# A change to a kernel

A Trainium2 kernel in raw Bass. Each change is traced through the code before it is run; then its result is given, and at the end why.

## The inputs

From the reference program:

~~~python
D_MODEL = 1024
BATCH = 1
SEQ = 2048
DEPTH = 1
CHUNK = 64
N_MIXERS = 4
HEAD_DIM = 64
N_HEADS = D_MODEL // HEAD_DIM
MIX_WIDTH = N_HEADS * HEAD_DIM
A_KV_HEADS = 2
A_WINDOW = 128
A_WINDOW_CHUNKS = A_WINDOW // CHUNK
B_QBLOCK = 128
C_KERNEL = 31
C_CHANNELS = MIX_WIDTH
D_PREV_CHUNKS = 8
D_BAND = D_PREV_CHUNKS + 1
D_MAX_REL = 128
D_REL_SIZE = (CHUNK - 1) + D_MAX_REL + 1
N_MEM = 256
MEM_HEADS = 4
MEM_WIDTH = MEM_HEADS * HEAD_DIM
BRANCH_WIDTH = MIX_WIDTH + MEM_WIDTH
EPS = 1e-6
NEG = -1e30
A_IN = N_HEADS * HEAD_DIM + 2 * A_KV_HEADS * HEAD_DIM
B_IN = 3 * MIX_WIDTH + N_HEADS
C_IN = 2 * C_CHANNELS
D_IN = 3 * MIX_WIDTH
MIXER_IN = (A_IN, B_IN, C_IN, D_IN)
kernel_name = 'hybrid_streaming_encoder_block'
_drawn_inputs = setup_inputs
def setup_inputs(seed: int = 0) -> dict:
    key = jax.random.key(seed)
    ks = jax.random.split(key, 26)
    f32 = jnp.float32
    def nrm(k, shape, scale):
        return jax.random.normal(k, shape, f32) * scale
    def gain(k, shape):
        return 1.0 + 0.1 * jax.random.normal(k, shape, f32)
    nA, nB, nC, nD = (len(range(m, DEPTH, N_MIXERS)) for m in range(N_MIXERS))
    def cols(m):
        return MIXER_IN[m] + MEM_WIDTH + BRANCH_WIDTH
    return {
        'x': nrm(ks[0], (BATCH, SEQ, D_MODEL), 1.0),
        'mem': nrm(ks[1], (BATCH, N_MEM, D_MODEL), 1.0),
        'norm_g': gain(ks[2], (DEPTH, D_MODEL)),
        'mem_q_norm_g': gain(ks[3], (DEPTH, HEAD_DIM)),
        'w_out': nrm(ks[4], (DEPTH, BRANCH_WIDTH, D_MODEL), BRANCH_WIDTH ** -0.5),
        'a_w_in': nrm(ks[5], (nA, D_MODEL, cols(0)), D_MODEL ** -0.5),
        'a_q_norm_g': gain(ks[6], (nA, HEAD_DIM)),
        'a_k_norm_g': gain(ks[7], (nA, HEAD_DIM)),
        'a_sink': nrm(ks[8], (nA, N_HEADS), 0.5),
        'b_w_in': nrm(ks[9], (nB, D_MODEL, cols(1)), D_MODEL ** -0.5),
        'b_f_bias': 1.0 + 0.5 * jax.random.normal(ks[10], (nB, N_HEADS), f32),
        'b_q_norm_g': gain(ks[11], (nB, HEAD_DIM)),
        'b_k_norm_g': gain(ks[12], (nB, HEAD_DIM)),
        'c_w_in': nrm(ks[13], (nC, D_MODEL, cols(2)), D_MODEL ** -0.5),
        'c_pw_bias': nrm(ks[14], (nC, 2 * C_CHANNELS), 0.02),
        'c_dw_w': nrm(ks[15], (nC, C_KERNEL, C_CHANNELS), C_KERNEL ** -0.5),
        'c_dw_bias': nrm(ks[16], (nC, C_CHANNELS), 0.02),
        'c_ln_g': gain(ks[17], (nC, C_CHANNELS)),
        'c_ln_b': nrm(ks[18], (nC, C_CHANNELS), 0.02),
        'd_w_in': nrm(ks[19], (nD, D_MODEL, cols(3)), D_MODEL ** -0.5),
        'd_q_norm_g': gain(ks[20], (nD, HEAD_DIM)),
        'd_k_norm_g': gain(ks[21], (nD, HEAD_DIM)),
        'd_rel_bias': nrm(ks[22], (nD, N_HEADS, D_REL_SIZE), 0.5),
        'mem_norm_g': gain(ks[23], (D_MODEL,)),
        'mem_w_kv': nrm(ks[24], (D_MODEL, 2 * MEM_WIDTH), D_MODEL ** -0.5),
        'mem_k_norm_g': gain(ks[25], (HEAD_DIM,)),
    }
def setup_inputs(seed=0):
    import zlib
    import numpy as np
    out = dict(_drawn_inputs(seed))
    spreads = {}
    factors = {'mem_q_norm_g': 8.0,
     'a_q_norm_g': 4.417,
     'a_k_norm_g': 4.775,
     'a_sink': 64.0,
     'mem_norm_g': 8.0,
     'mem_k_norm_g': 8.0}
    for name, (base, spread) in spreads.items():
        noise = np.random.default_rng([zlib.crc32(name.encode()), seed]).standard_normal(out[name].shape)
        drawn = base * np.exp(spread * noise) if base else spread * noise
        out[name] = __import__('jax').numpy.asarray(drawn.astype(out[name].dtype))
    for name, factor in factors.items():
        out[name] = (out[name] * factor).astype(out[name].dtype)
    return out
~~~

## The kernel

This version passes the check below. Parts that the changes do not touch are left out, as marked.

~~~python
from contextlib import ExitStack
import concourse.bass as bass
from concourse import mybir
F32 = mybir.dt.float32
F32R = mybir.dt.float32r
BF16 = mybir.dt.bfloat16
ALU = mybir.AluOpType
ACT = mybir.ActivationFunctionType
AX = mybir.AxisListType
P = 128
D_MODEL, SEQ, N_MEM = 1024, 2048, 256
HD = 64
CHUNK = 64
N_HEADS, KV_HEADS, MEM_HEADS = 16, 2, 4
EPS = 1e-6
BLOCK = 512
BLOCKS = SEQ // BLOCK
TILES = BLOCK // P
KT = D_MODEL // P
YT = (N_HEADS + MEM_HEADS) // 2
PAIRS = N_HEADS // 2
CPB = BLOCK // CHUNK
BIG = 3.0e38
A_KV, A_Q0, A_Q1 = 0, 8, 16
G_0, G_1, G_2 = 24, 28, 36
O_0, O_1 = 44, 54
STEPS = 64
LEAD = 3
WRING = 4
YRING = 3
UNITS = STEPS // 2
A_ENDS = (7, 15, 23)
G_ENDS = {27: (0, 2), 35: (2, 4), 43: (6, 4)}
O_ENDS = {53: 0, 63: 1}
FINALS = (*A_ENDS, *G_ENDS, *O_ENDS)
PRO_CHUNKS = KT
MEM_UNITS = 8
WIN_UNITS = 16
N_UNITS = MEM_UNITS + WIN_UNITS
T_LAG, PV_LAG = 2, 3
MEM_START, WIN_START, WIN_SPAN = 4 * 13, 4 * 28, 59
SLOTS = {}
# ... lines 43 to 46 left out
def stage(q, lag):
    if q not in SLOTS:
        return []
    first, units, i = SLOTS[q]
    return [first + i - lag] if 0 <= i - lag < units else []
def outputs_of(q):
    return [u for u in stage(q, PV_LAG) if u in PV_UNITS]
MEM_UNIT = ((0, 0), (1, 0), (1, 1), (0, 1), (2, 0), (3, 0), (3, 1), (2, 1))
PT_SLOT = [(0, 1, 2, 1)[u % 4] if u < MEM_UNITS else u % 2 for u in range(N_UNITS)]
PV_UNITS = [u for u in range(N_UNITS) if u >= MEM_UNITS or u % 2 == 1]
MEM_PVS = MEM_UNITS // 2
TP_AT = {(23, 1): ("r", 0, 0)}
# ... lines 59 to 61 left out
        TP_AT[divmod(q + 1 if outputs_of(q - 2) else q, 4)] = ("q", s, t)
for q in SLOTS:
    for u in stage(q, T_LAG):
        TP_AT[divmod(q + 1, 4)] = ("p", u, 0)
TP_ORDER = sorted(TP_AT)
TP_INDEX = {key: i for i, key in enumerate(TP_ORDER)}
TP_OF = {TP_AT[key]: TP_INDEX[key] for key in TP_ORDER}
TP_HI = {}
for key in TP_ORDER:
    if TP_AT[key][0] == "p":
        TP_HI[key] = len(TP_HI)
PRO_TP = 2
TURNS = sorted([(4 * n + t, "tp") for n, t in TP_AT] + [(q + 2, "y") for q in SLOTS if outputs_of(q)])
TURN_OF = {turn: i for i, turn in enumerate(TURNS)}
BANKS = 3
assert len(TURNS) % BANKS == 0 and len({q for q, _ in TURNS}) == len(TURNS)
X_SPLIT = {46 + 2 * k: k for k in range(KT)}
X_SQUARE = {2: 0, 3: 1, 4: 2, 5: 3}
V_EVEN = 21
Y_GATE = {38: 0, 39: 1, **{42 + k: k for k in range(2, YT)}}
def banks(n):
    return sum(2 if e == 27 else 4 for e in FINALS if e <= n)
def bank_free(n, t):
    return {A_KV: ("o_done", t - 3), A_Q0: ("u_raw", t + 1), A_Q1: ("u_raw", 4 + t + 1), G_0: ("u_raw", 8 + t + 1),
            G_1: ("g_raw", t + 1) if t < 2 else ("u_raw", 8 + t + 1), G_2: ("g_raw", 2 + t + 1),
            O_0: ("g_raw", 6 + t + 1), O_1: ("o_done", t + 1)}[n]
POOL_LO = range(32, 48)
class Count:
    def __init__(self, sem, per, base):
        self.sem, self.per, self.base = sem, per, base
    def at(self, turn, n):
        return turn * self.per + (self.base + n)
def encoder_layer(nc, x, xT, mem, memT, w_in, w_gate0, w_out, w_kv, norm_gains, gains, sink, ident_d, alibi, out):
    ctx = ExitStack()
    with ctx:
        def sb(name, shape, dt=F32):
            return ctx.enter_context(nc.sbuf_tensor(name, shape, dt))
        def count(name, per, base):
            return Count(ctx.enter_context(nc.semaphore(name)), per, base)
# ... lines 101 to 104 left out
        gx = sb("gx", [P, 2, KT])
        u_tok = sb("u_tok", [P, TILES, 512])
        tmp = sb("tmp", [P, 2, 512])
        qT = sb("qT", [P, CPB, 8, CHUNK])
        kTo = sb("kT_odd", [P, TILES, P])
        kTe = sb("kT_even", [P, TILES + 1, 2, CHUNK])
        vO = sb("v_odd", [P, TILES, KV_HEADS, 2 * HD], F32R)
        vE = sb("v_even", [P, TILES + 1, KV_HEADS, 2 * HD], F32R)
        mk = sb("mk", [P, MEM_HEADS, 2, N_MEM], F32R)
        mv = sb("mv", [P, 2, MEM_HEADS, 2 * HD], F32R)
        ps = sb("p_score", [P, 3, 512])
        pT = sb("pT", [P, 3, 2, 512], F32R)
        y = sb("y", [P, YT, BLOCK])
        gate = sb("gate", [P, YT, BLOCK])
# ... lines 119 to 123 left out
        gn = sb("gn", [P, 4])
# ... lines 125 to 141 left out
        acc = [ctx.enter_context(nc.psum_tensor(f"acc{i}", [P, 512], F32)) for i in range(TILES)]
        turn = [ctx.enter_context(nc.psum_tensor(f"turn{i}", [P, 512], F32)) for i in range(BANKS)]
        sc = ctx.enter_context(nc.psum_tensor("sc", [P, 512], F32))
# ... lines 145 to 157 left out
        x_lo = count("x_lo", KT, 2 * KT)
        x_sq = count("x_sq", 4, 2)
        x_var = count("x_var", 4, 2)
        x_r = count("x_r", 4, 2)
        r_diag = count("r_diag", 1, 0)
        u_raw = count("u_raw", 12, 2)
        u_sq = count("u_sq", 12, 2)
        u_ss = count("u_ss", 12, 2)
        u_var = count("u_var", 12, 2)
        u_r = count("u_r", 12, 2)
        u_n = count("u_n", 12, 2)
        v_hi = count("v_hi", 4, 2)
        v_lo = count("v_lo", 4, 2)
        v_even = count("v_even", 1, 0)
        halo = count("halo", 1, 1)
        tp_full = count("tp_full", len(TP_ORDER), PRO_TP)
        tp_hi = count("tp_hi", len(TP_HI), 0)
        mk_hi = count("mk_hi", 0, 2)
        mq_hi = count("mq_hi", TILES, 0)
        tp_free = count("tp_free", len(TP_ORDER), PRO_TP)
        sc_full = count("sc_full", N_UNITS, 0)
        sc_neg = count("sc_neg", N_UNITS, 0)
        sk_arg = count("sk_arg", WIN_UNITS, 0)
        p_exp = count("p_exp", N_UNITS, 0)
        d_sum = count("d_sum", WIN_UNITS, 0)
        p_rinv = count("p_rinv", N_UNITS, 0)
        p_norm = count("p_norm", N_UNITS, 0)
        y_full = count("y_full", len(PV_UNITS), 0)
        y_half = count("y_half", len(PV_UNITS), 0)
        y_free = count("y_free", len(PV_UNITS), 0)
        g_raw = count("g_raw", YT, 0)
        g_th = count("g_th", YT, 0)
        g_done = count("g_done", YT, 0)
        y_prod = count("y_prod", YT, 0)
        y_hi = count("y_hi", 2 * YT, 0)
        y_lo = count("y_lo", 2 * YT, 0)
        res_full = count("res_full", 32, 0)
        o_done = count("o_done", 8, 4)
        stored = count("stored", 128, 64)
        gx_full = count("gx_full", 0, 16)
        bias_set = count("bias_set", 0, 4)
        const = count("const", 0, 64)
        ready = count("ready", 0, 0)
        def step_over(b, n):
            if n in FINALS or n == -1:
                return acc_done, acc_done.at(b, banks(n))
            return step_done, step_done.at(b, sum(m not in FINALS for m in range(n + 1)))
        def lo_done(b, c):
            turns, c = divmod(c, STEPS)
            who = w_lo_pool if c in POOL_LO else w_lo
            return who, who.at(b, turns * who.per + sum((m in POOL_LO) == (c in POOL_LO) for m in range(c + 1)))
        def tp_bank(key):
            return turn[TURN_OF[4 * key[0] + key[1], "tp"] % BANKS]
        Y_TURNS = [i for i, (_, kind) in enumerate(TURNS) if kind == "y"]
        def y_bank(u):
            return turn[Y_TURNS[PV_UNITS.index(u)] % BANKS]
        def bank_read(b, i):
            if i < BANKS:
                return tp_free, tp_free.at(b, 0)
            q, kind = TURNS[i - BANKS]
            who = tp_free if kind == "tp" else y_free
            return who, who.at(b, sum(k == kind for _, k in TURNS[:i - BANKS + 1]))
        block = ctx.enter_context(nc.Block())
        def w_unit(u):
            if u < 12:
                return w_in[u // 4, :, (u % 4) * 1024:(u % 4 + 1) * 1024]
            if u < 14:
                return w_gate0[:, (u - 12) * 1024:(u - 11) * 1024]
            if u < 22:
                return w_in[3 + (u - 14) // 4, :, ((u - 14) % 4) * 1024:((u - 14) % 4 + 1) * 1024]
            return w_out[(u - 22) // 5, :, ((u - 22) % 5) * 1024:((u - 22) % 5 + 1) * 1024]
        slope_dist = rbc[:, 0:PAIRS + 2 * P]
        def x_tok(t):
            return y[:, 2 * t:2 * t + 2, :].rearrange("p a b -> p (a b)")
        def mem_tok(t):
            return (u_tok[:, 2:4, :], y[:, 8:10, :])[t].rearrange("p a b -> p (a b)")
        def mem_feat(k):
            return (xraw[:, k // 2, :] if k < 4 else gate[:, 6 + k // 2, :])[:, (k % 2) * 256:(k % 2 + 1) * 256]
        def kv_unit(u):
            return raw[:, u, :] if u < 2 else res[:, 2 * (u - 2):2 * (u - 1), :].rearrange("p a b -> p (a b)")
        def kv_chunk(c):
            return kv_unit(c // 2)[:, (c % 2) * 512:(c % 2 + 1) * 512]
        def kv_landed(c):
            return raw_full[c // 2] if c < 4 else kv_full[c // 2 - 2]
        mq = ys[:, 0:2].rearrange("p a b n -> p (a b) n")
        def head_pair(bank, a, cols):
            return bank[64 * a:64 * a + 64, cols].rearrange("p (k t) -> p k t", k=2)
        y_lows = xraw[:, 0, :]
        def heads(ap):
            return ap.rearrange("p (h d) -> p h d", d=HD)
        def raw_chunk(c):
            return raw[:, (c // 2) % 2, (c % 2) * 512:(c % 2 + 1) * 512]
        @block.sync
        def _(sp):
            def load(dst, src, signal):
                sp.dma_start(dst, src).then_inc(signal.sem, 16)
# ... lines 254 to 306 left out
        def _(pool):
            pool.memset(zeros[:], 0.0).then_inc(ready.sem, 1)
            pool.memset(half[:], -0.5).then_inc(ready.sem, 1)
            pool.memset(kTe[:, 0, 1, :], 0.0).then_inc(ready.sem, 1)
            pool.memset(ones[:], 1.0).then_inc(ready.sem, 1)
            pool.sem_inc(stored.sem, 64)
            pool.sem_inc(o_done.sem, 4)
            def power(out_, in_):
                return pool.tensor_tensor(out_, in_, half[:, 0:in_.shape[1]], ALU.pow)
            def x_power(col, val):
                pool.wait_ge(x_var.sem, val)
                power(xr[:, col:col + 1], xvar[:, col:col + 1]).then_inc(x_r.sem, 1)
            pool.wait_ge(ready.sem, 4)
            x_power(4, 1)
            x_power(5, 2)
            for t in range(2):
                pool.wait_ge(u_var.sem, t + 1)
                power(ur[:, t, 0:4], uvar[:, t, 0:4]).then_inc(u_r.sem, 1)
            pool.wait_ge(const.sem, 64)
            for table, which in ((0, 0), (1, 1), (2, 0)):
                pool.tensor_tensor(bias[:, table],
                                   slope_dist[:, PAIRS + which * P:PAIRS + (which + 1) * P].unsqueeze(1).to_broadcast(
                                       [P, PAIRS, P]),
                                   slope_dist[:, 0:PAIRS].unsqueeze(2).to_broadcast([P, PAIRS, P]),
                                   ALU.mult).then_inc(bias_set.sem, 1)
            pool.wait_ge(bias_set.sem, 3)
            pool.memset(bias[:, 2, :, CHUNK:], -1e30).then_inc(bias_set.sem, 1)
            with pool.Fori(0, BLOCKS) as b:
                for n in range(STEPS):
                    for t in range(4):
                        for u in stage(4 * n + t, 1):
                            pool.wait_ge(p_rinv.sem, p_rinv.at(b, u + 1))
                            segs = 2 if u < MEM_UNITS else 4
                            pv = ps[:, u % 3, :].rearrange("p (s k) -> p s k", s=segs)
                            pool.tensor_tensor(pv, pv, rinv[:, u % 3, 0:segs].unsqueeze(2).to_broadcast(
                                [P, segs, 512 // segs]), ALU.mult).then_inc(p_norm.sem, 1)
                        if t == 0 and n + LEAD in POOL_LO:
                            c = n + LEAD
                            pool.wait_ge(w_hi.sem, w_hi.at(b, c + 1))
                            pool.tensor_tensor(ws[:, c % WRING, 1, :], raw_chunk(c), ws[:, c % WRING, 0, :].bitcast(F32),
                                               ALU.subtract).then_inc(w_lo_pool.sem, 1)
                    for s, e in enumerate(A_ENDS):
                        if n in (e + 1, e + 2):
                            for t in (2 * (n - e - 1), 2 * (n - e - 1) + 1):
                                pool.wait_ge(u_var.sem, u_var.at(b, 4 * s + t + 1))
                                power(ur[:, t, :], uvar[:, t, :]).then_inc(u_r.sem, 1)
                    if n in X_SQUARE:
                        k = X_SQUARE[n]
                        x_power(k, x_var.at(b, k + 1))
                    if n in Y_GATE:
                        k = Y_GATE[n]
                        pool.wait_ge(y_free.sem, y_free.at(b, MEM_PVS if k < 2 else len(PV_UNITS)))
                        pool.wait_ge(g_done.sem, g_done.at(b, k + 1))
                        pool.tensor_tensor(y[:, k, :], y[:, k, :], gate[:, k, :], ALU.mult).then_inc(y_prod.sem, 1)
        @block.scalar
        def _(act):
            def hi_of_chunk(c, src, landed, how_many, over):
                act.wait_ge(landed.sem, how_many)
                if over is not None:
                    act.wait_ge(over[0].sem, over[1])
                act.activation(ws[:, c % WRING, 0, :], src, ACT.Copy).then_inc(w_hi.sem, 1)
            def x_square(col, src, landed, how_many, before):
                act.wait_ge(landed.sem, how_many)
                if before is not None:
                    act.wait_ge(x_sq.sem, before)
                act.activation(tmp[:].rearrange("p a b -> p (a b)"), src, ACT.Square, scale=D_MODEL ** -0.5,
                               accum_out=xss[:, col:col + 1]).then_inc(x_sq.sem, 1)
            def x_hi_part(k, cols, src, g, wait, value):
                act.wait_ge(wait.sem, value)
                return act.activation(xnT[:, 0, k, cols], src, ACT.Copy, scale=gx[:, g, k:k + 1])
            def kv_hi(c):
                over = None if c < 4 else (acc_done, 2) if c == 7 else (step_done, c - 3)
                hi_of_chunk(c, kv_chunk(c), kv_landed(c), 16, over)
            act.wait_ge(gx_full.sem, 16)
            for c in range(4):
                for k in (2 * c, 2 * c + 1):
                    x_hi_part(k, slice(0, 256), mem_feat(k), 1, memT_full[c], 16).then_inc(x_hi.sem, 1)
                kv_hi(c)
            for t in range(2):
# ... lines 386 to 389 left out
            for t in range(2):
                act.wait_ge(acc_done.sem, t + 1)
                act.activation(u_tok[:, t, 0:256], acc[t][:, 0:256], ACT.Copy, scale=xr[:, 4 + t:5 + t]).then_inc(u_raw.sem, 1)
                act.wait_ge(u_raw.sem, t + 1)
                act.activation(tmp[:, t, 0:256], u_tok[:, t, 0:256], ACT.Square, scale=HD ** -0.5).then_inc(u_sq.sem, 1)
            kv_hi(6)
            kv_hi(7)
            for k in range(KT):
                if k % 2 == 0:
                    over = (acc_done, 4) if k == 6 else (step_done, 4 + k // 2)
                    act.wait_ge(over[0].sem, over[1])
                x_hi_part(k, slice(0, 512), gate[:, k, :], 0, xT_full[k // 2], 16).then_inc(x_hi.sem, 1)
                if k < LEAD:
                    hi_of_chunk(k, raw_chunk(k), raw_full[k // 2], 32, (step_done, k + 4))
                if k == 0:
                    for t in range(2):
                        act.wait_ge(acc_done.sem, 3 + t)
                        act.activation(mv[:, t, :, 0:HD], heads(acc[2 + t][:, 0:256]), ACT.Copy,
                                       scale=xr[:, 4 + t:5 + t]).then_inc(v_hi.sem, 1)
            for t in range(2):
                act.wait_ge(tp_full.sem, t + 1)
                act.wait_ge(const.sem, 64)
                for a in range(2):
                    for half_ in range(2):
                        last = act.activation(mk[64 * half_:64 * half_ + 64, a::2, 0, t * P:(t + 1) * P],
                                              head_pair(turn[t], a, slice(0, 256)), ACT.Copy,
                                              scale=gn[64 * a:64 * a + 64, 3:4])
                last.then_inc(mk_hi.sem, 1)
            def exponentials(b, u):
                r = u % 3
                segs = 2 if u < MEM_UNITS else 4
                w = 512 // segs
                act.wait_ge(sc_neg.sem, sc_neg.at(b, u + 1))
                for s in range(segs):
                    last = act.activation(ps[:, r, s * w:(s + 1) * w], ps[:, r, s * w:(s + 1) * w], ACT.Exp,
                                          bias=nmax[:, r, s:s + 1], scale=-1.0, accum_out=den[:, r, s:s + 1])
                if u >= MEM_UNITS:
                    act.wait_ge(sk_arg.sem, sk_arg.at(b, u - MEM_UNITS + 1))
                    last = act.activation(esk[:, r, :], dsk[:, r, :], ACT.Exp)
                last.then_inc(p_exp.sem, 1)
            def y_low(b, u):
                index = PV_UNITS.index(u)
                yb = y_bank(u)
                act.wait_ge(y_full.sem, y_full.at(b, index + 1))
                if index > 0:
                    act.wait_ge(y_free.sem, y_free.at(b, index if u < MEM_UNITS else max(MEM_PVS, index - 1)))
                if u < MEM_UNITS:
                    for hp in range(2):
                        last = act.activation(y_lows[64 * hp:64 * hp + 64, 0:256],
                                              yb[64:128, hp * 256:(hp + 1) * 256], ACT.Copy)
                else:
                    g = (u - MEM_UNITS) % 2
                    last = act.activation(y_lows[64 * g:64 * g + 64, :], yb[64:128, :], ACT.Copy)
                last.then_inc(y_half.sem, 1)
            with act.Fori(0, BLOCKS) as b:
                for n in range(STEPS):
# ... lines 446 to 459 left out
                    for t in range(4):
# ... lines 461 to 463 left out
                        if key in TP_HI:
                            i = TP_AT[key][1]
                            act.wait_ge(tp_full.sem, tp_full.at(b, TP_INDEX[key] + 1))
                            act.activation(pT[:, PT_SLOT[i], 0, :], tp_bank(key)[:], ACT.Copy).then_inc(tp_hi.sem, 1)
                        if key in TP_AT and TP_AT[key][:2] == ("q", 0):
                            tile = TP_AT[key][2]
# ... lines 470 to 478 left out
                        for s, e in enumerate(A_ENDS):
                            if n in (e + 1, e + 2) and t % 2 == 0:
                                tile = 2 * (n - e - 1) + t // 2
                                if s == 0:
                                    act.activation(vO[:, tile, :, 0:HD], heads(u_tok[:, tile, P:2 * P]),
                                                   ACT.Copy).then_inc(v_hi.sem, 1)
                                act.wait_ge(u_ss.sem, u_ss.at(b, 4 * s + tile - 1))
                                act.activation(tmp[:, tile % 2, :], u_tok[:, tile, :], ACT.Square,
                                               scale=HD ** -0.5).then_inc(u_sq.sem, 1)
                        if n - 1 in G_ENDS and t < G_ENDS[n - 1][1]:
                            k = G_ENDS[n - 1][0] + t
# ... lines 490 to 492 left out
                        if n in A_ENDS:
# ... lines 494 to 497 left out
                            act.activation(u_tok[:, t, :], acc[t][:], ACT.Copy,
                                           scale=xr[:, t:t + 1]).then_inc(u_raw.sem, 1)
                    if O_0 - 2 <= n < STEPS - 2:
                        i = n + 2 - O_0
                        over = step_over(b, n - 1)
                        act.wait_ge(y_prod.sem, y_prod.at(b, min(i, YT - 1) + 1))
                        act.wait_ge(over[0].sem, over[1])
                        act.activation(ys[:, i % YRING, 0, :], y[:, i % YT, :], ACT.Copy).then_inc(y_hi.sem, 1)
                    if n in A_ENDS:
                        act.wait_ge(u_raw.sem, u_raw.at(b, 4 * A_ENDS.index(n) + 4))
        @block.vector
        def _(dve):
            def lo_of_chunk(c, src, val):
                dve.wait_ge(w_hi.sem, val)
                dve.tensor_tensor(ws[:, c % WRING, 1, :], src, ws[:, c % WRING, 0, :].bitcast(F32),
                                  ALU.subtract).then_inc(w_lo.sem, 1)
            def x_mean(col, val):
                dve.wait_ge(x_sq.sem, val)
                dve.tensor_scalar(xvar[:, col:col + 1], xss[:, col:col + 1], EPS, None, ALU.add).then_inc(x_var.sem, 1)
            def x_lo_part(k, cols, src, g, val):
                dve.wait_ge(x_hi.sem, val)
                dve.scalar_tensor_tensor(out=xnT[:, 1, k, cols], in0=src, scalar=gx[:, g, k:k + 1],
                                         in1=xnT[:, 0, k, cols].bitcast(F32), op0=ALU.mult,
                                         op1=ALU.subtract).then_inc(x_lo.sem, 1)
            def head_squares(t, heads, sq_val, ss_val):
                dve.wait_ge(u_sq.sem, sq_val)
                dve.tensor_reduce(uss[:, t, 0:heads], tmp[:, t % 2, 0:heads * HD].rearrange("p (h d) -> p h d", d=HD),
                                  AX.X, ALU.add).then_inc(u_ss.sem, 1)
                dve.wait_ge(u_ss.sem, ss_val)
                dve.tensor_scalar(uvar[:, t, 0:heads], uss[:, t, 0:heads], EPS, None, ALU.add).then_inc(u_var.sem, 1)
            def scale_heads(t, h0, h1):
                v = u_tok[:, t, h0 * HD:h1 * HD].rearrange("p (h d) -> p h d", d=HD)
                return dve.tensor_tensor(v, v, ur[:, t, h0:h1].unsqueeze(2).to_broadcast([P, h1 - h0, HD]), ALU.mult)
            def kv_lo(c):
                lo_of_chunk(c, kv_chunk(c), c + 1)
            for c in range(4):
                for k in (2 * c, 2 * c + 1):
                    x_lo_part(k, slice(0, 256), mem_feat(k), 1, k + 1)
                kv_lo(c)
            for t in range(2):
# ... lines 538 to 541 left out
            dve.wait_ge(ready.sem, 4)
            dve.tensor_scalar(nsnk[:], snk[:], -1.0, None, ALU.mult).then_inc(ready.sem, 1)
            dve.tensor_scalar(gn[:, 0:2], gn[:, 0:2], HD ** -0.5, None, ALU.mult).then_inc(ready.sem, 1)
            dve.tensor_copy(vE[64:128, 0, :, :].rearrange("p a b -> p (a b)"), zeros[64:128, :].to_broadcast([64, 256])).then_inc(halo.sem, 1)
            dve.wait_ge(ready.sem, 6)
            for t in range(2):
                head_squares(t, 4, t + 1, t + 1)
            kv_lo(6)
            kv_lo(7)
            for t in range(2):
                dve.wait_ge(u_r.sem, t + 1)
                scale_heads(t, 0, 4).then_inc(u_n.sem, 1)
            for k in range(KT):
                x_lo_part(k, slice(0, 512), gate[:, k, :], 0, KT + k + 1)
                if k < LEAD:
                    lo_of_chunk(k, raw_chunk(k), PRO_CHUNKS + k + 1)
                if k == 0:
                    for t in range(2):
                        dve.wait_ge(v_hi.sem, t + 1)
                        dve.scalar_tensor_tensor(out=mv[:, t, :, HD:], in0=heads(acc[2 + t][:, 0:256]),
                                                 scalar=xr[:, 4 + t:5 + t], in1=mv[:, t, :, 0:HD].bitcast(F32), op0=ALU.mult,
                                                 op1=ALU.subtract).then_inc(v_lo.sem, 1)
            for t in range(2):
                dve.wait_ge(mk_hi.sem, t + 1)
                for a in range(2):
                    for half_ in range(2):
                        h = slice(64 * half_, 64 * half_ + 64)
                        last = dve.scalar_tensor_tensor(out=mk[h, a::2, 1, t * P:(t + 1) * P],
                                                        in0=head_pair(turn[t], a, slice(0, 256)), scalar=gn[h, 3:4],
                                                        in1=mk[h, a::2, 0, t * P:(t + 1) * P].bitcast(F32),
                                                        op0=ALU.mult, op1=ALU.subtract)
                last.then_inc(tp_free.sem, 1)
            def scores(b, u):
                r = u % 3
                if u < MEM_UNITS:
                    for s in range(2):
                        last = dve.tensor_tensor_reduce(
                            ps[:, r, s * 256:(s + 1) * 256], sc[:, s * 256:(s + 1) * 256],
                            zeros[:].to_broadcast([P, 256]), -1.0, BIG,
                            ALU.add, ALU.min, nmax[:, r, s:s + 1])
                    last.then_inc(sc_neg.sem, 1)
                    return
                c, g = (u - MEM_UNITS) // 2, (u - MEM_UNITS) % 2
                table = 2 if c == 0 else c % 2
                for s in range(4):
                    pair = 4 * g + s
                    last = dve.tensor_tensor_reduce(
                        ps[:, r, s * P:(s + 1) * P], sc[:, s * P:(s + 1) * P], bias[:, table, pair, :], -1.0,
                        nsnk[:, pair:pair + 1], ALU.add, ALU.min, nmax[:, r, s:s + 1])
                last.then_inc(sc_neg.sem, 1)
                dve.wait_ge(sc_neg.sem, sc_neg.at(b, u + 1))
                dve.tensor_tensor(dsk[:, r, :], nmax[:, r, :], nsnk[:, 4 * g:4 * g + 4],
                                  ALU.subtract).then_inc(sk_arg.sem, 1)
            def denominators(b, u):
                r = u % 3
                segs = 2 if u < MEM_UNITS else 4
                dve.wait_ge(p_exp.sem, p_exp.at(b, u + 1))
                if u >= MEM_UNITS:
                    dve.tensor_tensor(dtot[:, r, :], den[:, r, :], esk[:, r, :], ALU.add).then_inc(d_sum.sem, 1)
                    dve.wait_ge(d_sum.sem, d_sum.at(b, u - MEM_UNITS + 1))
                total = den if u < MEM_UNITS else dtot
                dve.reciprocal(rinv[:, r, 0:segs], total[:, r, 0:segs]).then_inc(p_rinv.sem, 1)
            def tp_event(b, n, place):
# ... lines 605 to 609 left out
                if kind == "p":
                    dve.wait_ge(tp_hi.sem, tp_hi.at(b, TP_HI[key] + 1))
                    dve.tensor_tensor(pT[:, PT_SLOT[s], 1, :], bank[:], pT[:, PT_SLOT[s], 0, :].bitcast(F32),
                                      ALU.subtract).then_inc(tp_free.sem, 1)
                    return
                if (kind, s) == ("q", 0):
# ... lines 616 to 618 left out
                if kind == "r":
                    dve.tensor_scalar(rbc[:], bank[:], 0.5, None, ALU.mult).then_inc(tp_free.sem, 1)
                elif s == 0:
                    if t == TILES - 1:
# ... lines 623 to 625 left out
                    for a in range(2):
                        last = dve.scalar_tensor_tensor(out=mq[64:128, a::2, t * P:(t + 1) * P],
                                                        in0=head_pair(bank, a, slice(P, 3 * P)), scalar=gn[0:64, 1:2],
                                                        in1=mq[0:64, a::2, t * P:(t + 1) * P].bitcast(F32),
                                                        op0=ALU.mult, op1=ALU.subtract)
                    last.then_inc(tp_free.sem, 1)
                else:
                    j0 = 4 * (s - 1)
                    for cc in range(2):
                        last = dve.tensor_scalar(qT[:, 2 * t + cc, j0:j0 + 4, :],
                                                 bank[:].rearrange("p (j c q) -> p j c q", c=2, q=CHUNK)[:, :, cc, :],
                                                 gn[:, 0:1], None, ALU.mult)
                    last.then_inc(tp_free.sem, 1)
            def y_out(b, u):
                yb = y_bank(u)
                dve.wait_ge(y_half.sem, y_half.at(b, PV_UNITS.index(u) + 1))
                if u < MEM_UNITS:
                    t, a = min(MEM_UNIT[u - 1], MEM_UNIT[u])
                    for hp in range(2):
                        h = slice(64 * hp, 64 * hp + 64)
                        last = dve.tensor_tensor(y[h, a, t * P:(t + 2) * P], yb[0:64, hp * 256:(hp + 1) * 256],
                                                 y_lows[h, 0:256], ALU.add)
                else:
                    c, g = (u - MEM_UNITS) // 2, (u - MEM_UNITS) % 2
                    h = slice(64 * g, 64 * g + 64)
                    last = dve.tensor_tensor(y[h, 2:10, c * CHUNK:(c + 1) * CHUNK],
                                             yb[0:64, :].rearrange("p (j q) -> p j q", q=CHUNK),
                                             y_lows[h, :].rearrange("p (j q) -> p j q", q=CHUNK), ALU.add)
                last.then_inc(y_free.sem, 1)
            def place(b, n, t):
                q = 4 * n + t
                scored = stage(q, 0)
                for u in scored:
                    if u == MEM_UNITS:
                        dve.wait_ge(bias_set.sem, 4)
                    dve.wait_ge(sc_full.sem, sc_full.at(b, u + 1))
                for u in stage(q, 1):
                    denominators(b, u)
                if scored and stage(q, 1):
                    scores(b, scored.pop())
                for u in outputs_of(q - 3):
                    y_out(b, u)
                tp_event(b, n, t)
                if t == 0 and n + LEAD not in POOL_LO:
                    lo_of_chunk(n + LEAD, raw_chunk(n + LEAD), w_hi.at(b, n + LEAD + 1))
                for u in scored:
                    scores(b, u)
                accumulator(b, n, t)
                if n - 2 in G_ENDS and t < G_ENDS[n - 2][1]:
                    k = G_ENDS[n - 2][0] + t
                    dve.wait_ge(g_th.sem, g_th.at(b, k + 1))
                    dve.scalar_tensor_tensor(out=gate[:, k, :], in0=u_tok[:, t, :] if k >= 2 else tmp[:, t, :],
                                             scalar=1.0, in1=gate[:, k, :], op0=ALU.add,
                                             op1=ALU.mult).then_inc(g_done.sem, 1)
            def accumulator(b, n, t):
                if n in G_ENDS and t >= 4 - G_ENDS[n][1]:
                    k0, kn = G_ENDS[n]
                    i = t - (4 - kn)
                    dve.wait_ge(acc_done.sem, acc_done.at(b, 12 + k0 + i + 1))
                    dve.tensor_tensor(gate[:, k0 + i, :], acc[i][:], rbc[:], ALU.mult).then_inc(g_raw.sem, 1)
                if n in O_ENDS:
                    o = O_ENDS[n]
                    if t == 0:
                        dve.wait_ge(res_full.sem, res_full.at(b, 16 * (o + 1)))
                    dve.wait_ge(acc_done.sem, acc_done.at(b, 22 + 4 * o + t + 1))
                    dve.tensor_tensor(res[:, t, :], acc[t][:], res[:, t, :], ALU.add).then_inc(o_done.sem, 1)
            def head_norms(b, n, half_):
                for s, e in enumerate(A_ENDS):
                    if n in (e + 1, e + 2):
                        t = 2 * (n - e - 1) + half_
                        head_squares(t, 8, u_sq.at(b, 4 * s + t + 1), u_ss.at(b, 4 * s + t + 1))
                        if s == 0:
                            dve.wait_ge(v_hi.sem, v_hi.at(b, t + 1))
                            dve.tensor_tensor(vO[:, t, :, HD:], heads(u_tok[:, t, P:2 * P]),
                                              vO[:, t, :, 0:HD].bitcast(F32), ALU.subtract).then_inc(v_lo.sem, 1)
                    if n in (e + 2, e + 3):
                        t = 2 * (n - e - 2) + half_
                        dve.wait_ge(u_r.sem, u_r.at(b, 4 * s + t + 1))
                        if s == 0:
# ... lines 705 to 708 left out
            with dve.Fori(0, BLOCKS) as b:
                for n in range(STEPS):
                    if n == 22:
                        dve.wait_ge(x_r.sem, x_r.at(b, 0))
                        for t in range(TILES):
                            last = dve.tensor_scalar(tmp[:, 0, t * P:(t + 1) * P], ident[:], xr[:, t:t + 1], None,
                                                     ALU.mult)
                        last.then_inc(r_diag.sem, 1)
# ... lines 717 to 719 left out
                    if n == V_EVEN:
                        dve.wait_ge(v_lo.sem, v_lo.at(b, TILES))
                        dve.wait_ge(halo.sem, halo.at(b, 0))
                        dve.tensor_copy(vE[0:64, 0:TILES].rearrange("p t a d -> p (t a d)"),
# ... lines 724 to 735 left out
                    if O_0 - 2 <= n < STEPS - 2:
                        i = n + 2 - O_0
                        dve.wait_ge(y_hi.sem, y_hi.at(b, i + 1))
                        dve.tensor_tensor(ys[:, i % YRING, 1, :], y[:, i % YT, :], ys[:, i % YRING, 0, :].bitcast(F32),
                                          ALU.subtract).then_inc(y_lo.sem, 1)
                    if n == 48:
                        dve.wait_ge(y_full.sem, y_full.at(b, len(PV_UNITS)))
# ... lines 743 to 746 left out
        def _(pe):
            PASSES = ((0, 0), (0, 1), (1, 0))
            for c in range(PRO_CHUNKS):
# ... lines 750 to 752 left out
                for t in range(2):
                    bank = acc[t if c < 4 else 2 + t][:, 0:256]
                    for kk in range(2):
                        k = 2 * (c % 4) + kk
                        for i, (a, w) in enumerate(PASSES):
                            last = pe.matmul(bank, xnT[:, a, k, t * P:(t + 1) * P],
                                             ws[:, c % WRING, w, kk * 256:(kk + 1) * 256],
                                             start=(k == 0 and i == 0), stop=(k == KT - 1 and i == 2))
                    if c % 4 == 3:
                        last.then_inc(acc_done.sem, 1)
                if c % 4 < 3:
                    last.then_inc(step_done.sem, 1)
            pe.wait_ge(const.sem, 64)
            for t in range(2):
                pe.wait_ge(u_n.sem, t + 1)
                for j in range(2):
                    last = pe.transpose(turn[t][:, j * P:(j + 1) * P], u_tok[:, t, j * P:(j + 1) * P], ident[:])
                last.then_inc(tp_full.sem, 1)
            pe.wait_ge(v_lo.sem, 2)
            def qk(b, u):
                s = sc
                if u > 0:
                    pe.wait_ge(sc_neg.sem, sc_neg.at(b, u))
                if u == MEM_UNITS:
                    pe.wait_ge(halo.sem, halo.at(b, 0))
                if u < MEM_UNITS:
                    t, a = MEM_UNIT[u]
                    pe.wait_ge(tp_free.sem, tp_free.at(b, TP_OF["q", 0, t] + 1))
                    for hp in range(2):
                        head = 2 * hp + a
                        for part in range(2):
                            last = pe.matmul(s[:, hp * 256:(hp + 1) * 256], mq[:, head, t * P:(t + 1) * P],
                                             mk[:, head, part, :], start=(part == 0), stop=(part == 1))
                else:
                    c, g = (u - MEM_UNITS) // 2, (u - MEM_UNITS) % 2
                    t = c // 2
                    pe.wait_ge(tp_free.sem, tp_free.at(b, TP_OF["q", 2, t] + 1))
                    h = slice(64 * g, 64 * g + 64)
                    keys = kTo[h, t, :] if c % 2 else kTe[h, t, :, :].rearrange("p a b -> p (a b)")
                    for p in range(4):
                        last = pe.matmul(s[:, p * P:(p + 1) * P],
                                         qT[h, c, 2 * p:2 * p + 2, :].rearrange("p a b -> p (a b)"), keys,
                                         start=True, stop=True)
                last.then_inc(sc_full.sem, 1)
            def p_transposes(b, u, bank):
                pe.wait_ge(p_norm.sem, p_norm.at(b, u + 1))
                for j in range(4):
                    i = (j % 2) * 2 + j // 2 if u < MEM_UNITS else j
                    last = pe.transpose(bank[:, j * P:(j + 1) * P], ps[:, u % 3, i * P:(i + 1) * P], ident[:])
                return last
            def pv(b, u):
                pe.wait_ge(tp_free.sem, tp_free.at(b, TP_OF["p", u, 0] + 1))
                yb = y_bank(u)
                free = bank_read(b, Y_TURNS[PV_UNITS.index(u)])
# ... lines 807 to 825 left out
            def tp_event(b, n, place):
# ... lines 827 to 833 left out
                if kind == "r":
                    pe.wait_ge(r_diag.sem, r_diag.at(b, 1))
                    pe.matmul(bank[:], ones[:], tmp[:, 0, :], start=True, stop=True).then_inc(tp_full.sem, 1)
                    return
                if kind == "p":
# ... lines 839 to 862 left out
            with pe.Fori(0, BLOCKS) as b:
                for n in range(STEPS):
                    split = lo_done(b, n)
                    pe.wait_ge(split[0].sem, split[1])
                    if n >= O_0:
                        pe.wait_ge(y_lo.sem, y_lo.at(b, n - O_0 + 1))
                    if n < KT:
                        pe.wait_ge(x_lo.sem, x_lo.at(b, n + 1 - KT))
                    for t in range(4):
                        for u in outputs_of(4 * n + t - 2):
                            pv(b, u)
                        for u in stage(4 * n + t, 0):
                            qk(b, u)
                        tp_event(b, n, t)
                        ops, first, final = group(b, n, t)
                        if first:
                            who, how_many = bank_free(n, t)
                            cnt = {"o_done": o_done, "u_raw": u_raw, "g_raw": g_raw}[who]
                            pe.wait_ge(cnt.sem, cnt.at(b, how_many))
                        for i, (lhs, rhs) in enumerate(ops):
                            last = pe.matmul(acc[t % 2 if G_0 <= n < G_1 else t][:], lhs, rhs, start=(first and i == 0),
                                             stop=(final and i == len(ops) - 1))
                        if final:
                            last.then_inc(acc_done.sem, 1)
                    if not final:
                        last.then_inc(step_done.sem, 1)
def head_columns():
    import numpy as np
    d = np.arange(HD)
    mem_cols = [N_HEADS * HD + h * HD + d for h in (0, 2, 1, 3)]
    win_cols = [h * HD + d for j in range(PAIRS) for h in (j, PAIRS + j)]
    return np.concatenate(mem_cols), np.concatenate(win_cols)
def alibi_constants():
    import numpy as np
    slopes = np.float32(2.0) ** (np.float32(-8.0) * np.arange(1, N_HEADS + 1, dtype=np.float32) / np.float32(N_HEADS))
    dist = np.abs(np.arange(CHUNK)[:, None] - np.arange(2 * CHUNK)[None, :] + CHUNK).astype(np.float32)
    even = np.concatenate([dist[:, CHUNK:], dist[:, :CHUNK]], axis=1)
    by_pair = np.repeat(-slopes.reshape(PAIRS, 2).T, CHUNK, axis=0)
    return np.concatenate([by_pair, np.tile(even, (2, 1)), np.tile(dist, (2, 1))], axis=1)
def kernel(**inputs):
# ... lines 903 to 916 left out
    def chunks(w):
        k, n = w.shape
        return w.reshape(k // P, P, n).transpose(1, 0, 2).reshape(P, -1)
# ... lines 920 to 923 left out
    arrays = {
# ... lines 925 to 934 left out
        "gains": np.stack([np.tile(np.asarray(g), 2) for g in gains], axis=1),
# ... lines 936 to 941 left out
    for name, a in arrays.items():
        a = np.ascontiguousarray(a)
        feeds[f"in_{name}"] = a
        args.append(nc.dram_tensor(f"in_{name}", a.shape, F32, kind="ExternalInput").ap())
    args.append(nc.dram_tensor("out_0", (SEQ, D_MODEL), F32, kind="ExternalOutput").ap())
# ... lines 947 to 950 left out
~~~

## The check

Each version is built for the chip and then run in the instruction-level simulator with its race detector on. The run must end, and the outputs must be finite and agree with the reference within bounds. A version can fail by a data race, a semaphore race, a deadlock, NaN or inf, wrong values, a read of memory that it has not written, or a refusal by the build. The simulator fills memory that was never written with NaN and refuses most reads of bytes that still belong to an earlier tile.

## Change 1, to the kernel above

~~~diff
--- before.py
+++ after.py
@@ -77,6 +77,7 @@
 assert len(TURNS) % BANKS == 0 and len({q for q, _ in TURNS}) == len(TURNS)
 X_SPLIT = {46 + 2 * k: k for k in range(KT)}
 X_SQUARE = {2: 0, 3: 1, 4: 2, 5: 3}
+SILU = {(e + 2 + t // 2, 1 + 2 * (t % 2)): (k0 + t, t) for e, (k0, kn) in G_ENDS.items() for t in range(kn)}
 V_EVEN = 21
 Y_GATE = {38: 0, 39: 1, **{42 + k: k for k in range(2, YT)}}
 def banks(n):
@@ -173,6 +174,7 @@
         tp_full = count("tp_full", len(TP_ORDER), PRO_TP)
         tp_hi = count("tp_hi", len(TP_HI), 0)
         mk_hi = count("mk_hi", 0, 2)
+        mk_both = count("mk_both", 0, 2)
         mq_hi = count("mq_hi", TILES, 0)
         tp_free = count("tp_free", len(TP_ORDER), PRO_TP)
         sc_full = count("sc_full", N_UNITS, 0)
@@ -331,6 +333,15 @@
                                    ALU.mult).then_inc(bias_set.sem, 1)
             pool.wait_ge(bias_set.sem, 3)
             pool.memset(bias[:, 2, :, CHUNK:], -1e30).then_inc(bias_set.sem, 1)
+            pool.wait_ge(bias_set.sem, 4)
+            for t in range(2):
+                pool.wait_ge(tp_free.sem, t + 1)
+                if t:
+                    pool.wait_ge(mk_both.sem, t)
+                cols = slice(t * P, (t + 1) * P)
+                pool.tensor_copy(mk[64:128, :, :, cols].rearrange("p h a n -> p (h a) n"),
+                                 mk[0:64, :, :, cols].rearrange("p h a n -> p (h a) n").bitcast(F32)).then_inc(mk_both.sem, 1)
+            pool.wait_ge(mk_both.sem, 2)
             with pool.Fori(0, BLOCKS) as b:
                 for n in range(STEPS):
                     for t in range(4):
@@ -410,10 +421,8 @@
                 act.wait_ge(tp_full.sem, t + 1)
                 act.wait_ge(const.sem, 64)
                 for a in range(2):
-                    for half_ in range(2):
-                        last = act.activation(mk[64 * half_:64 * half_ + 64, a::2, 0, t * P:(t + 1) * P],
-                                              head_pair(turn[t], a, slice(0, 256)), ACT.Copy,
-                                              scale=gn[64 * a:64 * a + 64, 3:4])
+                    last = act.activation(mk[0:64, a::2, 0, t * P:(t + 1) * P], head_pair(turn[t], a, slice(0, 256)),
+                                          ACT.Copy, scale=gn[64 * a:64 * a + 64, 3:4])
                 last.then_inc(mk_hi.sem, 1)
             def exponentials(b, u):
                 r = u % 3
@@ -564,12 +573,10 @@
             for t in range(2):
                 dve.wait_ge(mk_hi.sem, t + 1)
                 for a in range(2):
-                    for half_ in range(2):
-                        h = slice(64 * half_, 64 * half_ + 64)
-                        last = dve.scalar_tensor_tensor(out=mk[h, a::2, 1, t * P:(t + 1) * P],
-                                                        in0=head_pair(turn[t], a, slice(0, 256)), scalar=gn[h, 3:4],
-                                                        in1=mk[h, a::2, 0, t * P:(t + 1) * P].bitcast(F32),
-                                                        op0=ALU.mult, op1=ALU.subtract)
+                    last = dve.scalar_tensor_tensor(out=mk[0:64, a::2, 1, t * P:(t + 1) * P],
+                                                    in0=head_pair(turn[t], a, slice(0, 256)), scalar=gn[0:64, 3:4],
+                                                    in1=mk[0:64, a::2, 0, t * P:(t + 1) * P].bitcast(F32),
+                                                    op0=ALU.mult, op1=ALU.subtract)
                 last.then_inc(tp_free.sem, 1)
             def scores(b, u):
                 r = u % 3
@@ -671,10 +678,10 @@
                 for u in scored:
                     scores(b, u)
                 accumulator(b, n, t)
-                if n - 2 in G_ENDS and t < G_ENDS[n - 2][1]:
-                    k = G_ENDS[n - 2][0] + t
+                if (n, t) in SILU:
+                    k, i = SILU[n, t]
                     dve.wait_ge(g_th.sem, g_th.at(b, k + 1))
-                    dve.scalar_tensor_tensor(out=gate[:, k, :], in0=u_tok[:, t, :] if k >= 2 else tmp[:, t, :],
+                    dve.scalar_tensor_tensor(out=gate[:, k, :], in0=u_tok[:, i, :] if k >= 2 else tmp[:, i, :],
                                              scalar=1.0, in1=gate[:, k, :], op0=ALU.add,
                                              op1=ALU.mult).then_inc(g_done.sem, 1)
             def accumulator(b, n, t):
@@ -768,13 +775,14 @@
                 for j in range(2):
                     last = pe.transpose(turn[t][:, j * P:(j + 1) * P], u_tok[:, t, j * P:(j + 1) * P], ident[:])
                 last.then_inc(tp_full.sem, 1)
-            pe.wait_ge(v_lo.sem, 2)
             def qk(b, u):
                 s = sc
                 if u > 0:
                     pe.wait_ge(sc_neg.sem, sc_neg.at(b, u))
                 if u == MEM_UNITS:
                     pe.wait_ge(halo.sem, halo.at(b, 0))
+                if u == 0:
+                    pe.wait_ge(mk_both.sem, 2)
                 if u < MEM_UNITS:
                     t, a = MEM_UNIT[u]
                     pe.wait_ge(tp_free.sem, tp_free.at(b, TP_OF["q", 0, t] + 1))
@@ -879,6 +887,8 @@
                             who, how_many = bank_free(n, t)
                             cnt = {"o_done": o_done, "u_raw": u_raw, "g_raw": g_raw}[who]
                             pe.wait_ge(cnt.sem, cnt.at(b, how_many))
+                            if (n, t) == (A_KV, 2):
+                                pe.wait_ge(v_lo.sem, v_lo.at(b, 0))
                         for i, (lhs, rhs) in enumerate(ops):
                             last = pe.matmul(acc[t % 2 if G_0 <= n < G_1 else t][:], lhs, rhs, start=(first and i == 0),
                                              stop=(final and i == len(ops) - 1))
~~~

### Trace

1. Hunks in the diff's order.
 - `SILU` is a new dictionary from (n, t) to (gate column, tile).
 - `mk_both` is a new semaphore, per 0, base 2.
 - Pool prologue: waits on `bias_set` 4, `tp_free` t+1 and `mk_both`, plus two copies from `mk[0:64]` to `mk[64:128]`.
 - ACT prologue: the `half_` loop goes; `mk[0:64, a::2, 0]` only.
 - DVE prologue: the same for part 1, with scalar `gn[0:64, 3:4]`.
 - DVE `place`: the gate product moves to the `SILU` places; reads `u_tok[:, i]` or `tmp[:, i]`.
 - PE: `pe.wait_ge(v_lo.sem, 2)` before the loop is removed; `mk_both` is waited for at u == 0; `v_lo.at(b, 0)` is waited for at (A_KV, 2).

2. Is every byte of `mk` still written? Shape is [128, 4 heads, 2 parts, 256]. For t=0, ACT a=0 writes heads 0 and 2, part 0, columns 0:128, rows 0:64; a=1 writes heads 1 and 3 from bank rows 64:128. DVE writes the same heads in part 1. t=1 covers columns 128:256. The Pool copy takes all 4 heads and both parts for its columns, so rows 64:128 get the same 4 x 2 x 128 elements twice. Complete.

3. Are the values unchanged? Formerly both halves were the same product of the `head_pair` source with the gain in column 3. ACT's `scale=gn[64 * a:64 * a + 64, 3:4]` is as before. DVE formerly used `gn[h, 3:4]`, now always rows 0:64. `"gains": np.stack([np.tile(np.asarray(g), 2) ...` makes both halves equal, and the in-kernel scaling touches only `gn[:, 0:2]`. The upper half is now a copy of already rounded F32R words, so hi and lo stay a matching pair.

4. Is the Pool copy legal? Operands are SBUF only. Merging (h a) works: steps are 512 and 256 elements with a = 2, so one step of 256, count 8. Output and input are both [64, 8, 128], starting at partitions 64 and 0. Dim 0 steps one row. Pool already writes an F32R output in its `ws[..., 1, :]` subtraction. The shift of partitions means that a core writes rows outside its own sixteen; the Trainium skill's GPSIMD page asks for a completion wait before a read of rows that a different core wrote in the preceding Pool instruction. Here the source rows come from ACT and DVE, not Pool, so what matters is the waits below.

5. Is the copy's source finished? ACT's last write per t increments `mk_hi`; DVE waits `mk_hi` t+1, writes part 1, and `last.then_inc(tp_free.sem, 1)`. Pool waits `tp_free` >= t+1. ACT and DVE are strict FIFO, and the increment is on the producing instruction, so `tp_free` 1 carries both parts for columns 0:128. DVE and ACT may write columns 128:256 meanwhile, which are disjoint bytes. Only DVE increments `tp_free`, and its loop increments start above 2.

6. Is PE's read ordered after both copies? Copy 1 is issued only after `mk_both` >= 1, and PE waits `mk_both` >= 2, so both have landed on all cores. For b = 1 to 3 the value stays 2 and the wait passes. `mk` has no printed writer in the loop.

7. Can Pool's new waits close a cycle? `tp_free` 2 needs DVE's prologue to end: x_lo, `ws` lows, `v_hi`, `mk_hi`, and `u_r` 1 and 2. Pool issued those `u_r` powers before. `mk_hi` needs `tp_full`, which needs `u_n` from DVE, before the new code. `bias_set` 4 needs `const` only. Chunks 0 to 2 are not in `POOL_LO`, which begins at 32. Nothing DVE, ACT or PE awaits there comes from Pool's loop, so Pool enters the loop late but does enter.

8. What did the removed `v_lo` wait protect? `acc[2]` and `acc[3]`, read by ACT (`v_hi`) and DVE (`v_lo`), and `mv`. Now PE may run n=0, t=0 and 1 early, into `acc[0]` and `acc[1]`. Who still reads these? ACT's `u_raw` copies only, in the printed lines; PE's transposes waited `u_n` 1 and 2, each reached through u_r, u_var, u_ss, u_sq, u_raw. So the reads are over. At t=2, `first` holds since n = A_KV starts the group, and `v_lo.at(0, 0)` = 2 stands before the `start` matmul. t=3 follows on PE. The `group` body is left out, but the bank is printed as `acc[t]` for n=0.

9. Other things the old wait ordered: n=0 operands have `lo_done` and `x_lo.at(0, 1 - 8)` = 16 - 7 = 9, the first DVE x_lo after sixteen. `mv` is read in `pv`, placed from n >= 13, after the wait on the same engine. The turn banks use `tp_free.at(b, 0)` as before. For b=1 the wait is 4 + 2 = 6: two prologue and four `vO` increments of block 0, all past by then; DVE alone makes them. At b=3 it is 14, again reached in block 2. No stall.

10. Could PE's early start upset a count that ACT awaits in the prologue? `step_done` from n=0 comes only after t=3, hence after `v_lo` 2; ACT's printed values there stop at 6, reached by the prologue steps alone. `acc_done` next rises at n=7. Harmless.

11. `SILU` by hand. e=27: (29,1)->(0,0), (29,3)->(1,1). e=35: (37,1)->(2,0), (37,3)->(3,1), (38,1)->(4,2), (38,3)->(5,3). e=43: (45,1)->(6,0), (45,3)->(7,1), (46,1)->(8,2), (46,3)->(9,3). Ten keys, all distinct, k rising in place order, so `g_done.at(b, k + 1)` keeps its meaning. The tile i equals the old t, so `u_tok[:, i]` is the tile the tanh used.

12. Is a tanh overwritten before its later read? `tmp` tiles 0 and 1: written by ACT at n=28, read at (29,1) and (29,3). ACT's head squares end at n=25; the next printed `tmp` writer is in the following block (the square code in the loop is left out). `u_tok` for k=2 to 5: last read at (38,3); the next tanh is at n=44. ACT lines 490 to 492 are left out, but such a tanh takes its input from a gate column with k >= 6, made by DVE's `g_raw` at n=43, behind the n=38 reads in DVE's FIFO. The u_tok reads for k=6 to 9 end at (46,3); the next overwrite is at n=7 of the next block, after `g_done` -> `y_prod` -> ACT's `y_hi` wait for column 9.

13. Does the delay deadlock the y chain? DVE at n=44 (i=2) needs `y_hi` 3, `y_prod` 3, `g_done` 3, made at (37,1). n=47 (i=5) needs `g_done` 6, at (38,3). n=48 (i=6) needs 7, at (45,1). n=51 (i=9) needs 10, at (46,3). Each producer comes earlier in DVE order. Pool's column 0 at n=38 needs `g_done` 1 from n=29, and column 9 at n=51 needs 10. All precede.

14. DVE port rule: the changed prologue instruction has `mk[0:64]` output, `mk[0:64]` and `gn[0:64]` in SBUF, and one PSUM tensor. The gate product has both tensors on partitions 0 to 127. The SBUF inputs start in one quadrant each time.

15. Weighing. The riskiest new access is the Pool read of `mk[0:64]` with its shifted write, closed by `pool.wait_ge(tp_free.sem, t + 1)` and, for PE, `pe.wait_ge(mk_both.sem, 2)`. The moved `v_lo` wait still precedes the first write of `acc[2]`. What stays open is the left-out ACT code around `tmp` and the tanh, where no printed line shows a conflict. The forecast is a pass.

Verdict before the run: it passes the check (chance of passing: 88 in 100).

### Result

The version passed the check.

## Why change 1 passed

A near version failed with a data race:

~~~text
RaceCondition: Serialization hazard (Pool instruction with Q7 core 4 writing SBUF partitions 64-79 then Pool instruction with Q7 core 0 writing SBUF partitions 64-79): the earlier instruction is Pool instruction #17 and engine Pool is only synchronized with Pool instructions through #16 when the current instruction issues; two Q7 cores both reading, or both writing, the same 16 SBUF partitions at the same time can corrupt data and hang the Pool engine (seen on trn2 hardware). Make the Pool engine wait for the earlier instruction's completion before it issues the current one.
Earlier instruction:
[cut]
~~~

From that version to this one:

~~~diff
--- before.py
+++ after.py
@@ -334,9 +334,13 @@
             pool.wait_ge(bias_set.sem, 3)
             pool.memset(bias[:, 2, :, CHUNK:], -1e30).then_inc(bias_set.sem, 1)
+            pool.wait_ge(bias_set.sem, 4)
             for t in range(2):
                 pool.wait_ge(tp_free.sem, t + 1)
+                if t:
+                    pool.wait_ge(mk_both.sem, t)
                 cols = slice(t * P, (t + 1) * P)
                 pool.tensor_copy(mk[64:128, :, :, cols].rearrange("p h a n -> p (h a) n"),
                                  mk[0:64, :, :, cols].rearrange("p h a n -> p (h a) n").bitcast(F32)).then_inc(mk_both.sem, 1)
+            pool.wait_ge(mk_both.sem, 2)
             with pool.Fori(0, BLOCKS) as b:
                 for n in range(STEPS):
~~~

The riskiest place is the new Pool copy, which shifts partitions: it reads `mk[0:64]` and writes `mk[64:128]`. The message states the rule that decides the case. Two Q7 cores that both read, or both write, the same 16 SBUF partitions at once are a hazard, and Pool must wait for the earlier instruction's completion. Cores are counted from the operand's start partition, so in the copy core 0 writes partitions 64-79, which core 4 writes in an instruction over all 128 partitions.

The near version lacks three waits. Its message pairs Pool instruction #17 (core 4 writing 64-79) with a later one (core 0 writing 64-79). It names no buffer; likely #17 is `pool.memset(bias[:, 2, :, CHUNK:], -1e30)` and the later one the first copy. In this version `pool.wait_ge(bias_set.sem, 4)` stands between them, and that memset makes the fourth increment.

`pool.wait_ge(mk_both.sem, t)` separates the two copies. `pool.wait_ge(mk_both.sem, 2)` separates the last copy from the loop's first full-height Pool instruction. Which of these last two is needed alone is not run. The data itself is ordered by `pool.wait_ge(tp_free.sem, t + 1)` before the copy and by PE's `pe.wait_ge(mk_both.sem, 2)`.

On a chip. No chip run of this version is shown, and a pass in the simulator leaves that open.

The trace in hindsight. The forecast was right, but the trace missed the rule that the near version broke. Step 4 says "what matters is the waits below" and considers only a read of rows that another Pool instruction wrote. False: two cores writing the same 16 partitions also need a completion wait, whatever the bytes, so `bias_set` 4 matters. Step 7 treats that wait only as a possible cycle. Step 6 orders copy 2 behind copy 1 but only for PE's read; no step uses Pool's last `mk_both` wait. Step 15 repeats the gap: it calls the shifted copy closed by `tp_free` and `mk_both` and leaves out `bias_set` 4. Step 9 gets the value 9 right but names it wrongly: the prologue's memory part makes eight `x_lo` increments, so 9 is the first one after eight, not after sixteen. Step 8's moved `v_lo` wait and step 11's ten keys recount correctly. Steps 8, 12 and 15 rest partly on left-out lines; the pass settles their doubts for the simulator.

To carry over. When a Pool instruction starting at another partition is added, check for a completion wait between it and its Pool neighbours on both sides, even where they share no bytes, because cores are counted from the operand's start partition.
